# A change to a kernel

A Trainium2 kernel in Tile. Each change is traced through the code before it is run; then its result is given, and at the end why.

## The inputs

From the reference program:

~~~python
D_MODEL = 1024
BATCH = 1
SEQ = 512
DEPTH = 2
N_MIXERS = 4
EXPAND = 2
D_INNER = EXPAND * D_MODEL
EPS = 1e-6
SSD_HEAD_DIM = 64
SSD_HEADS = D_INNER // SSD_HEAD_DIM
SSD_GROUPS = 8
SSD_HPG = SSD_HEADS // SSD_GROUPS
SSD_STATE = 128
SSD_CONV = 5
SSD_CHUNK = 128
SSD_CONV_DIM = D_INNER + 2 * SSD_GROUPS * SSD_STATE
SSD_PROJ = D_INNER + SSD_CONV_DIM + 2 * SSD_HEADS
GLA_HEADS = 4
GLA_DK = D_MODEL // 2 // GLA_HEADS
GLA_DV = D_INNER // GLA_HEADS
GLA_RANK = 16
GLA_NORMALIZER = 16.0
GLA_CHUNK = 64
GLA_QK = GLA_HEADS * GLA_DK
GLA_PROJ = 2 * GLA_QK + 2 * D_INNER + 2 * GLA_RANK
HY_ORDER = 2
HY_SHORT = 3
HY_EMB = 33
HY_BANDS = (HY_EMB - 1) // 2
HY_FFN = 64
HY_INNER = 2
HY_FAST_PCT = 0.3
HY_SLOW_PCT = 1.5
HY_TARGET = 1e-2
HY_PROJ = (HY_ORDER + 2) * D_INNER
HY_FILT = 2 * HY_ORDER * D_INNER
ML_HEADS = 4
ML_DH = D_INNER // ML_HEADS
ML_DK = ML_DH // 2
ML_CONV = 5
ML_CHUNK = 64
ML_PROJ = 3 * D_INNER + 4 * ML_HEADS
DEPTH_2 = 1
CONV_CH = D_MODEL // 2
def setup_inputs(seed=0):
    out = dict(first_inputs(seed))
    for name, value in second_inputs(seed + 1).items():
        if name != "x":
            out[name + "_2"] = value
    return out
def setup_inputs(seed=0):
    import zlib
    import numpy as np
    out = dict(_drawn_inputs(seed))
    spreads = {}
    factors = {'ssd_d': 5.594,
     'ssd_gnorm': 3.005,
     'gla_norm': 3.199,
     'gla_b_gate': 8.0,
     'gla_onorm': 6.421,
     'norm_mix_g_2': 6.617,
     'conv_b_2': 4.364,
     'conv_ln_g_2': 7.59,
     'conv_ln_b_2': 8.0,
     'q_norm_g_2': 8.0,
     'kv_norm_g_2': 8.0,
     'norm_xattn_g_2': 8.0,
     'norm_mem_g_2': 8.0,
     'norm_mlp_g_2': 10.12,
     'final_norm_g_2': 7.969}
    for name, (base, spread) in spreads.items():
        noise = np.random.default_rng([zlib.crc32(name.encode()), seed]).standard_normal(out[name].shape)
        drawn = base * np.exp(spread * noise) if base else spread * noise
        out[name] = jnp.asarray(drawn.astype(out[name].dtype))
    for name, factor in factors.items():
        out[name] = (out[name] * factor).astype(out[name].dtype)
    return out
~~~

## The kernel

This version passes the check below. Parts that the changes do not touch are left out, as marked.

~~~python
import math
import numpy as np
from contextlib import ExitStack, contextmanager
from itertools import chain
import concourse.bass as bass
import concourse.tile as tile
from concourse import mybir
from concourse.masks import make_identity
from concourse._compat import with_exitstack
F32 = mybir.dt.float32
F32R = mybir.dt.float32r
I32 = mybir.dt.int32
# ... lines 13 to 15 left out
PSUM = bass.MemoryType.PSUM
DRAM = bass.MemoryType.DRAM
P = 128
S = 512
NT = 4
D = 1024
KD = 8
# ... lines 23 to 27 left out
class Cols:
    def __init__(self, kb, items):
        self.kb = kb
        self.at = {}
# ... lines 32 to 37 left out
        self.todo = [[] for _ in range(nt)]
# ... lines 39 to 46 left out
    def load(self):
        nc, kb = self.kb.nc, self.kb
# ... lines 49 to 53 left out
        for t, parts in enumerate(self.todo):
            used = max(o + m for o, m, _ in parts)
            ps = kb.psc.tile([P, P], F32, tag="sa", name="colps")
            nc.tensor.transpose(ps[:, :used], raw[:used, t, :], kb.ident[:used, :used])
            nc.scalar.copy(self.cols[:, t * P : t * P + used], ps[:, :used])
# ... lines 59 to 64 left out
    def tile(self, shape, dtype, tag, name):
        return self.pool.tile(shape, dtype, tag=tag, name=name, bufs=self.banks[tag])
class KB:
    def __init__(self, ctx, tc, I, out):
        self.tc, self.nc, self.I, self.out = tc, tc.nc, I, out
# ... lines 70 to 72 left out
        self.wraw = pool("wraw", 2)
        self.wsp = pool("wsp", WSP)
        self.act = pool("act", 1)
        self.pmm = pool("pmm", PMM, space=PSUM)
        self.dram = pool("dram", 1, space=DRAM)
        self.ident = self.const.tile([P, P], F32, name="ident")
        make_identity(nc, self.ident)
# ... lines 80 to 86 left out
    def small_banks(self, ctx, name, **banks):
        self.psc = PsumTags(ctx.enter_context(self.tc.tile_pool(name=name, bufs=1, space=PSUM)), **banks)
    def by_hand(self):
        return self.tc.manual_schedule(engines={self.nc.tensor.engine})
    def early(self):
        return self.tc.high_priority(offset=EARLY)
# ... lines 93 to 104 left out
    def split(self, v):
        nc = self.nc
        k, n = v.shape[1], v.shape[2]
        hi = self.wsp.tile([P, 1024], F32R, tag="wh", name="whi")[:, : k * n].rearrange("p (k n) -> p k n", n=n)
        lo = self.wsp.tile([P, 1024], F32R, tag="wl", name="wlo")[:, : k * n].rearrange("p (k n) -> p k n", n=n)
        with self.early():
            nc.scalar.copy(hi, v)
# ... lines 112 to 118 left out
    def drain(self, steps):
        for _ in steps:
            pass
    def chan(self, *a, **k):
        self.drain(self.chan_steps(*a, **k))
    def chan_steps(self, W, c0, m, emit, xh=None, xl=None, k=KD):
        xh = self.uh if xh is None else xh
        xl = self.ul if xl is None else xl
        n = xh.shape[2]
        per = 2048 // (k * P)
        for i0 in range(0, m, per):
            g = min(per, m - i0)
            raw = self.load_w(W[:, c0 + i0 * P : c0 + (i0 + g) * P], k)
            step = max(1, 1024 // (k * P))
            for j0 in range(0, g, step):
                gg = min(step, g - j0)
                hi, lo = self.split(raw[:, :, j0 * P : (j0 + gg) * P])
                for j in range(gg):
                    ps = self.pmm.tile([P, S], F32, tag="mm", name="mmps")
                    for kk in range(k):
                        self.mm3(ps[:, :n], hi[:, kk, j * P : (j + 1) * P], lo[:, kk, j * P : (j + 1) * P],
                                 xh[:, kk, :], xl[:, kk, :], kk == 0, kk == k - 1)
                        if kk == k - 1:
                            emit(i0 + j0 + j, ps[:, :n])
                        yield
    def tok(self, *a, **k):
        self.drain(self.tok_steps(*a, **k))
    def tok_steps(self, W, c0, emit, xh=None, xl=None, k=KD, width=256):
        xh = self.uh if xh is None else xh
        xl = self.ul if xl is None else xl
        nt = xh.shape[2] // P
        raw = self.load_w(W[:, c0 : c0 + width], k)
        q = max(1, 1024 // width)
        parts = []
        for k0 in range(0, k, q):
            parts.append(self.split(raw[:, k0 : min(k, k0 + q), :]))
        for t in range(nt):
            ps = self.pmm.tile([P, S], F32, tag="mm", name="mmps")
            for kk in range(k):
                hi, lo = parts[kk // q]
                self.mm3(ps[:, :width], xh[:, kk, t * P : (t + 1) * P], xl[:, kk, t * P : (t + 1) * P],
                         hi[:, kk % q, :], lo[:, kk % q, :], kk == 0, kk == k - 1)
                if kk == k - 1:
                    emit(t, ps[:, :width])
                yield
    def hilo(self, hi, lo, src, scale):
        nc = self.nc
        nc.scalar.activation(hi, src, AF.Copy, scale=scale) if not isinstance(scale, float) or scale != 1.0 else nc.scalar.copy(hi, src)
# ... lines 167 to 171 left out
    def sums(self, acc):
        nc = self.nc
        n = acc.shape[1] // P
        ps = self.psc.tile([P, NT, 2], F32, tag="sa", name="stps")
# ... lines 176 to 189 left out
    def row_bcast(self, rs, dst):
        nc = self.nc
        n = rs.shape[1]
        ps = self.psc.tile([P, S], F32, tag="sa", name="rbps")
        for j in range(n):
            nc.tensor.matmul(ps[:, j * P : (j + 1) * P], lhsT=rs[:, j : j + 1].to_broadcast([P, P]), rhs=self.ident,
                             start=True, stop=True)
        nc.scalar.copy(dst, ps[:, : n * P])
# ... lines 198 to 205 left out
    def norm(self, gname, name):
# ... lines 207 to 211 left out
        R = self.const.tile([P, S], F32, tag="R", name="R")
        self.row_bcast(rs, R)
        rh = self.const.tile([P, NT], F32, name=name + "h")
        self.nc.vector.tensor_scalar(out=rh, in0=rs, scalar1=0.5, scalar2=None, op0=ALU.mult)
        return rs, rh, R
    def load_x(self, x, gain, xtile):
# ... lines 218 to 221 left out
        row = [self.act.tile([1, S], F32, tag="nacc", name="xgain", bufs=2) for _ in range(2)]
# ... lines 223 to 228 left out
        for q in range(2):
            ps = self.psc.tile([P, S], F32, tag="sa", name="xgps")
            nc.tensor.matmul(ps, lhsT=self.ones[0:1, :], rhs=row[q], start=True, stop=True)
            g.append(ps)
        for t in range(NT):
            nc.scalar.activation(self.hT[:, 0:2, :], xt[t].rearrange("p (a b) -> p a b", b=S), AF.Square,
                                 accum_out=st[:, 0, t : t + 1])
# ... lines 236 to 238 left out
        for t in range(NT):
            ts = slice(t * P, (t + 1) * P)
            for q in range(2):
# ... lines 242 to 245 left out
                ps = self.psc.tile([P, 4, P], F32, tag="sb", name="xps")
                for k in range(4):
                    nc.tensor.transpose(ps[:, k, :], b[:, k * P : (k + 1) * P], self.ident)
                h, l = self.uh[:, 4 * q : 4 * q + 4, ts], self.ul[:, 4 * q : 4 * q + 4, ts]
                nc.scalar.copy(h, ps)
                nc.vector.tensor_tensor(out=l, in0=ps, in1=h.bitcast(F32), op=ALU.subtract)
        self.xt = xt
    def load_h(self):
        nc, xt = self.nc, self.xt
        for t in range(NT):
            for q in range(2):
                ps = self.psc.tile([P, 4, P], F32, tag="sb", name="xps")
                for k in range(4):
                    nc.tensor.transpose(ps[:, k, :], xt[t][:, (4 * q + k) * P : (4 * q + k + 1) * P], self.ident)
                nc.scalar.copy(self.hT[:, 4 * q : 4 * q + 4, t * P : (t + 1) * P], ps)
    def out_proj(self, *a, **k):
        self.drain(self.out_steps(*a, **k))
    def out_steps(self, W, r0, parts, m0=0, m1=KD, ahead=1):
        nc = self.nc
        ks = [(h, l, i) for h, l in parts for i in range(h.shape[1])]
        k = len(ks)
        per = 2048 // (k * P)
        per = min(per, m1 - m0)
        step = min(per, 1024 // (k * P))
        split, raw = {}, {}
        def weights(m):
            i0, j0 = (m - m0) // per, (m - m0) // step
            if i0 not in raw:
                c = m0 + i0 * per
                raw[i0] = self.load_w(W[r0 : r0 + k * P, c * P : (c + per) * P], k)
            if j0 not in split:
                o = (j0 * step - i0 * per) * P
                split[j0] = self.split(raw[i0][:, :, o : o + step * P])
            j = (m - m0) % step
            return (w[:, :, j * P : (j + 1) * P] for w in split[j0])
        groups = [range(m0, m0 + ahead)] + [range(m, m + 1) for m in range(m0 + ahead, m1)]
        for ms in groups:
            tiles = {}
            for kk, (yh, yl, i) in enumerate(ks):
                for m in ms:
                    hi, lo = weights(m)
                    if kk == 0:
                        tiles[m] = self.pmm.tile([P, S], F32, tag="mm", name="ops")
                    self.mm3(tiles[m], hi[:, kk, :], lo[:, kk, :], yh[:, i, :], yl[:, i, :], kk == 0, kk == k - 1)
                    if kk == k - 1:
                        nc.vector.tensor_tensor(out=self.hT[:, m, :], in0=tiles[m], in1=self.hT[:, m, :], op=ALU.add)
                    yield
def rope_tables(kb, tmp):
    nc, I = kb.nc, kb.I
# ... lines 295 to 324 left out
    kb.sin = kb.const.tile(shp, F32, name="rsin")
    kb.cos = kb.const.tile(shp, F32, name="rcos")
# ... lines 327 to 332 left out
class SSD:
    G = 8
    def __init__(self, kb):
        self.kb = kb
        self.nc = kb.nc
        I = kb.I
        self.W = I["ssd_w_in"][0]
        self.Wo = I["ssd_w_out"][0]
    def prepare(self, ctx):
        kb, nc, I = self.kb, self.nc, self.kb.I
        kb.small_banks(ctx, "ssdp", sa=2, sb=3)
# ... lines 344 to 350 left out
        kb, nc, c = self.kb, self.nc, self.p1
# ... lines 352 to 357 left out
        kb.gg = kb.const.tile([P, KD], F32, name="gg")
        nc.vector.tensor_tensor(out=kb.gg, in0=kb.cols.cols[:, a : a + KD], in1=kb.cols.cols[:, b : b + KD], op=ALU.mult)
    def steps(self):
        kb, nc, I = self.kb, self.nc, self.kb.I
# ... lines 362 to 369 left out
        for i, (sg, op) in enumerate(((1, ALU.is_ge), (-1, ALU.is_ge), (-1, ALU.is_gt), (1, ALU.is_gt))):
            nc.gpsimd.affine_select(out=tri[:, i, :], in_=tri[:, i, :], pattern=[[sg, P]], compare_op=op, fill=0.0,
# ... lines 372 to 375 left out
        ps = kb.pmm.tile([64, S], F32, tag="mm", name="dtps")
# ... lines 377 to 379 left out
        nc.scalar.copy(xc, ps)
        pt = kb.psc.tile([P, NT, 64], F32, tag="sb", name="dtt")
        for j in range(NT):
            nc.tensor.transpose(pt[:, j, :], xc[:, j * P : (j + 1) * P], kb.ident[:64, :64])
        wk = c.tile([P, 6, NT * 64], F32, tag="sa", name="stw")
# ... lines 385 to 387 left out
        nc.vector.tensor_tensor(out=r3(xd), in0=pt, in1=row(0), op=ALU.add)
        nc.scalar.activation(ta, xd, AF.Abs)
        nc.scalar.activation(ta, ta, AF.Exp, scale=-1.0)
        nc.scalar.activation(rows[:, 1, :], rows[:, 1, :], AF.Exp)
        nc.vector.tensor_scalar(out=tb, in0=ta, scalar1=2.0, scalar2=None, op0=ALU.add)
        nc.vector.reciprocal(tb, tb)
# ... lines 394 to 402 left out
        pc = kb.psc.tile([64, NT, P], F32, tag="sb", name="cumc")
# ... lines 404 to 408 left out
        nc.scalar.copy(cum, pc)
# ... lines 410 to 413 left out
        for i in range(2):
            ps = kb.psc.tile([P, NT, 64], F32, tag="sb", name="cumt")
# ... lines 416 to 418 left out
        pe = kb.psc.tile([P, NT, 64], F32, tag="sb", name="etps")
        nc.tensor.matmul(pe, lhsT=kb.ones, rhs=r3(la), start=True, stop=True)
        self.nlb, self.ec, self.wt, self.et = (c.tile([P, NT, 64], F32, name=nm) for nm in ("nlb", "ec", "wt", "etb"))
        nc.scalar.activation(self.ec, sums[0], AF.Exp)
        nc.scalar.activation(self.wt, sums[1], AF.Exp)
        nc.scalar.activation(self.et, pe, AF.Exp)
# ... lines 425 to 428 left out
    def conv(self, ct, ps, acc):
        kb, nc = self.kb, self.nc
# ... lines 431 to 434 left out
        nc.scalar.copy(xp[:, 2 : S + 2], ps)
        nc.scalar.activation(acc, xp[:, 2 : S + 2], AF.Identity, scale=w(2), bias=self.cw[:, 160 + ct : 161 + ct])
# ... lines 437 to 441 left out
    def project_xbc(self, g):
        kb, nc = self.kb, self.nc
# ... lines 444 to 450 left out
        kb.chan(self.W, 2048 + 2048 + 128 * g, 1, xbc("B", 16 + g))
        kb.chan(self.W, 2048 + 3072 + 128 * g, 1, xbc("C", 24 + g))
        kb.chan(self.W, 2048 + 256 * g, 2, xbc("x", 2 * g))
        return dict(g=g, B=outs["B", 0], C=outs["C", 0], x=[outs["x", 0], outs["x", 1]])
    def transposes(self, st):
        kb, nc = self.kb, self.nc
        xt = st["xt"] = self.p2.tile([P, NT, 256], F32, tag="xtok", name="xtok")
        bt = st["bt"] = self.p2.tile([P, NT, P], F32, tag="btok", name="btok", bufs=1)
        for src, dst in ((st["B"], bt), (st["x"][0], xt[:, :, 0:P]), (st["x"][1], xt[:, :, P:])):
            ps = kb.psc.tile([P, NT, P], F32, tag="sa", name="xtp")
            for t in range(NT):
                nc.tensor.transpose(ps[:, t, :], src[:, t * P : (t + 1) * P], kb.ident)
            nc.scalar.copy(dst, ps)
    def project_z(self, st):
        kb, nc = self.kb, self.nc
# ... lines 466 to 470 left out
        kb.tok(self.W, 256 * st["g"], z)
    def decays(self, st):
        kb, nc = self.kb, self.nc
        h0 = 4 * st["g"]
        st["m"] = []
        for h in range(4):
            es = []
            for d in range(2):
# ... lines 479 to 482 left out
                nc.gpsimd.affine_select(out=e, in_=e, pattern=[[0, NT], [sg, P]], compare_op=ALU.is_ge, fill=-BIG,
                                        base=0, channel_multiplier=-sg)
                for c in range(NT):
                    nc.scalar.activation(e[:, c, :], e[:, c, :], AF.Exp, bias=self.nlb[:, c, row : row + 1])
# ... lines 487 to 489 left out
    def scan_a(self, st):
        kb, nc = self.kb, self.nc
# ... lines 492 to 494 left out
        cb = kb.psc.tile([P, NT, P], F32, tag="sa", name="cbps")
# ... lines 496 to 498 left out
        nc.scalar.copy(cbs, cb)
        sa = st["sa"] = self.p1.tile([P, NT, S], F32, tag="sa", name="sa")
        def delta(c, d0, d1):
# ... lines 502 to 506 left out
            ps = kb.psc.tile([P, 2, 256], F32, tag="sa", name="dsps")
# ... lines 508 to 513 left out
        L = lambda c: sa[:, c, 0:256]
        Rr = lambda c: sa[:, c, 256:512]
        d0 = delta(0, 0, 1)
        nc.scalar.copy(L(1), d0[:, 0, :])
        d3 = delta(3, 1, 2)
        nc.scalar.copy(Rr(2), d3[:, 1, :])
# ... lines 520 to 527 left out
    def scan_b(self, st):
        kb, nc = self.kb, self.nc
        g, xt, C, sa, zs, ms = (st[k] for k in ("g", "xt", "C", "sa", "zs", "m"))
# ... lines 531 to 536 left out
        for c in range(NT):
# ... lines 538 to 541 left out
            cs = kb.psc.tile([P, 2, 256], F32, tag="sa" if end else "sb", name="csps")
            nc.tensor.matmul(cs[:, d0:d1, :], lhsT=C[:, c * P : (c + 1) * P],
                             rhs=sa[:, c, :].rearrange("p (d n) -> p d n", d=2)[:, d0:d1, :], start=True, stop=True)
# ... lines 545 to 552 left out
            yp = kb.psc.tile([P, 256], F32, tag="sb", name="yps")
# ... lines 554 to 559 left out
            nc.scalar.activation(ti[:, 0, :], y, AF.Square, accum_out=ss[:, c : c + 1])
        st["ss"] = ss
    def scan_c(self, st):
        kb, nc = self.kb, self.nc
# ... lines 564 to 571 left out
        for i in range(2):
            ps = kb.psc.tile([P, S], F32, tag="sb", name="ytp")
            for c in range(NT):
                nc.tensor.transpose(ps[:, c * P : (c + 1) * P], yg[:, c, i * P : (i + 1) * P], kb.ident)
            kb.hilo(yh[:, i, :], yl[:, i, :], ps, kb.cols("ssd_gnorm", 2 * g + i))
        return yh, yl
    def run(self):
        kb = self.kb
        with ExitStack() as ctx:
# ... lines 581 to 583 left out
            def out(g0, n, m0=0, m1=KD):
                kb.out_proj(self.Wo, g0 * 256, [ys[g] for g in range(g0, g0 + n)], m0, m1)
# ... lines 586 to 604 left out
class GLA:
    def __init__(self, kb):
        self.kb = kb
# ... lines 608 to 610 left out
    def prepare(self, ctx):
        kb, nc, I = self.kb, self.nc, self.kb.I
        kb.small_banks(ctx, "glap", sa=2, sb=3)
# ... lines 614 to 622 left out
        nc.vector.tensor_scalar(out=self.w2, in0=kb.ident, scalar1=1.0, scalar2=None, op0=ALU.add)
        self.low = c.tile([P, P], F32, name="low")
        nc.gpsimd.memset(self.low, 1.0)
        nc.gpsimd.affine_select(out=self.low, in_=self.low, pattern=[[-1, P]], compare_op=ALU.is_gt, fill=0.0,
                                base=0, channel_multiplier=1)
        self.rs, self.rh, self.R = kb.norm("gla_norm", "rs_gla")
# ... lines 629 to 633 left out
        ps = kb.pmm.tile([32, S], F32, tag="mm", name="glps")
# ... lines 635 to 638 left out
        nc.gpsimd.tensor_tensor(out=self.gl, in0=self.gl, in1=self.R[:32], op=ALU.mult)
    def gates(self, h):
        kb, nc = self.kb, self.nc
# ... lines 642 to 645 left out
        for d in range(2):
            b = kb.cols("gla_b_gate", 4 * d + h)
            ps = kb.psc.tile([P, S], F32, tag="sa", name="lgps")
            nc.tensor.matmul(ps, lhsT=self.wg[:, d, h * P : (h + 1) * P], rhs=self.gl, start=True, stop=True)
            nc.scalar.activation(e[:, d, :], ps, AF.Abs, bias=b)
            pss.append(ps)
        nc.scalar.activation(e, e, AF.Exp, scale=-1.0)
        nc.scalar.activation(e, e, AF.Ln, bias=1.0)
        for d in range(2):
# ... lines 655 to 673 left out
            nc.scalar.activation(w[:, o], w[:, o], AF.Exp, scale=1.0 / 16)
# ... lines 675 to 677 left out
    def project(self, h):
        kb, nc = self.kb, self.nc
        q = self.p1.tile([P, S], F32, tag="q", name="q")
        k = self.p1.tile([P, S], F32, tag="k", name="k")
        def ev(dst, sc):
            def f(i, ps):
                if h == 0:
                    nc.vector.tensor_scalar(out=dst, in0=ps, scalar1=sc, scalar2=None, op0=ALU.mult)
                    nc.gpsimd.tensor_tensor(out=dst, in0=dst, in1=self.R, op=ALU.mult)
                else:
                    nc.vector.scalar_tensor_tensor(out=dst, in0=ps, scalar=sc, in1=self.R, op0=ALU.mult, op1=ALU.mult)
            return f
        kb.chan(self.W, 128 * h, 1, ev(q, 128 ** -0.5))
        kb.chan(self.W, 512 + 128 * h, 1, ev(k, 1.0))
        cms, ws = self.gates(h)
        qg, kg = [], []
        for d in range(2):
            for src, sc, dst, nm in ((q, 1.0 / 16, qg, "qg"), (k, -1.0 / 16, kg, "kg")):
                t = self.p1.tile([P, S], F32, tag=f"{nm}{d}", name=nm)
                nc.scalar.activation(t, cms[d], AF.Exp, scale=sc)
# ... lines 698 to 700 left out
        def values(j):
            def vf(t, ps):
                nc.scalar.activation(v[:, t, 256 * j : 256 * (j + 1)], ps, AF.Copy, scale=self.rs[:, t : t + 1])
            kb.tok(self.W, 1024 + 512 * h + 256 * j, vf)
        kt = []
        for d in range(2):
            values(d)
            ps = kb.psc.tile([P, NT, P], F32, tag="sa", name="ktp")
            cs = range(0, 3) if d == 0 else range(1, 4)
            for c in cs:
                nc.tensor.transpose(ps[:, c, :], kg[d][:, c * P : (c + 1) * P], kb.ident)
            t = self.p1.tile([P, NT, P], F32, tag=f"kt{d}", name="kt")
            nc.scalar.copy(t[:, cs[0] : cs[-1] + 1, :], ps[:, cs[0] : cs[-1] + 1, :])
            kt.append(t)
        return dict(h=h, qg=qg, kg=kg, kt=kt, v=v, ws=ws)
    def project_z(self, st):
        kb, nc = self.kb, self.nc
        h = st["h"]
        zs = self.p1.tile([P, NT, S], F32, tag="zs", name="zs")
        for j in range(2):
# ... lines 721 to 725 left out
            kb.tok(self.W, 3072 + 512 * h + 256 * j, zf)
        st["zs"] = zs
    def scan_a(self, st):
        kb, nc = self.kb, self.nc
        h, qg, kg, kt, v, ws = (st[n] for n in ("h", "qg", "kg", "kt", "v", "ws"))
        aps = []
        for d in range(2):
            ps = kb.psc.tile([P, NT, P], F32, tag="sa", name="atp")
# ... lines 734 to 742 left out
        for i in range(3):
            for d in range(2):
                c, n = (i, i + 1) if d == 0 else (3 - i, 2 - i)
                ps = kb.psc.tile([P, S], F32, tag="sa", name="dsp")
# ... lines 747 to 756 left out
    def scan_b(self, st):
        kb, nc = self.kb, self.nc
        qg, v, zs, att, T = (st[n] for n in ("qg", "v", "zs", "att", "T"))
        yg = self.p1.tile([P, NT, S], F32, tag="yg", name="yg")
        for c in range(NT):
            cs = slice(c * P, (c + 1) * P)
            ps = kb.psc.tile([P, S], F32, tag="sb", name="op")
# ... lines 764 to 769 left out
            nc.scalar.activation(sq, ps, AF.Square, accum_out=ss[:, 0:1])
# ... lines 771 to 776 left out
    def scan_c(self, st):
        kb, nc, yg = self.kb, self.nc, st["yg"]
        outs = []
        for i2 in range(2):
            yh = self.p2.tile([P, 2, S], F32R, tag="yh", name="yh", bufs=2)
            yl = self.p2.tile([P, 2, S], F32R, tag="yl", name="yl", bufs=2)
            for i in range(2):
                ps = kb.psc.tile([P, S], F32, tag="sb", name="ytp")
                j = 2 * i2 + i
                for c in range(NT):
                    nc.tensor.transpose(ps[:, c * P : (c + 1) * P], yg[:, c, j * P : (j + 1) * P], kb.ident)
# ... lines 788 to 790 left out
    def run(self):
        kb = self.kb
        with ExitStack() as ctx:
            self.prepare(ctx)
            for h in range(4):
# ... lines 796 to 799 left out
                if h > 0:
                    kb.out_proj(self.Wo, (h - 1) * 512, parts, 0, cut)
                self.scan_b(st)
                if h == 3:
                    kb.out_proj(self.Wo, (h - 1) * 512, parts, cut, KD)
                parts = self.scan_c(st)
            kb.out_proj(self.Wo, 3 * 512, parts)
NEG = -3.0e38
NG0 = 6
NG1 = 8
class Stack:
    def __init__(self, tiles):
        self.tiles = tiles
# ... lines 813 to 816 left out
class Block:
    def __init__(self, kb):
        self.kb = kb
        self.nc = kb.nc
        self.W = kb.I["w_in_2"][0]
    def prepare(self, ctx):
        kb, nc, I = self.kb, self.nc, self.kb.I
        kb.small_banks(ctx, "blkp", sa=2, sb=2, so=1)
# ... lines 825 to 829 left out
        nc.gpsimd.affine_select(out=self.cb, in_=self.cb, pattern=[[-1, P]], compare_op=ALU.is_ge, fill=NEG,
                                base=0, channel_multiplier=1)
    def enter(self):
        kb, nc = self.kb, self.nc
        acc = [kb.act.tile([P, S], F32, tag="nacc", name="nacc", bufs=2) for _ in range(2)]
        for k in range(KD):
            kb.hilo(kb.uh[:, k, :], kb.ul[:, k, :], kb.hT[:, k, :], kb.gg[:, k : k + 1])
            kb.squares(kb.hT[:, k, :], acc[0], k == 0)
            kb.squares(kb.hT[:, k, :], acc[1], k == 0, kb.cols("final_norm", k))
        s1, s2 = kb.sums(acc[0]), kb.sums(acc[1])
        st = kb.const.tile([P, 4, NT], F32, name="enst")
        ms, r1, m2, r2 = (st[:, i, :] for i in range(4))
        nc.vector.tensor_scalar(out=ms, in0=s1, scalar1=1.0 / D, scalar2=EPS, op0=ALU.mult, op1=ALU.add)
        kb.power(r1, ms)
        nc.vector.tensor_tensor(out=m2, in0=r1, in1=r1, op=ALU.mult)
        nc.vector.tensor_tensor(out=m2, in0=s2, in1=m2, op=ALU.mult)
        nc.vector.tensor_scalar(out=m2, in0=m2, scalar1=1.0 / D, scalar2=EPS, op0=ALU.mult, op1=ALU.add)
        kb.power(r2, m2)
        nc.vector.tensor_tensor(out=r2, in0=r2, in1=r1, op=ALU.mult)
        self.R = kb.const.tile([P, S], F32, tag="R", name="R")
        kb.row_bcast(r2, self.R)
        R1 = kb.act.tile([P, S], F32, tag="nacc", name="R1", bufs=2)
        kb.row_bcast(r1, R1)
        with kb.later(400):
            for k in range(KD):
                nc.vector.scalar_tensor_tensor(out=kb.hT[:, k, :], in0=kb.hT[:, k, :], scalar=kb.cols("final_norm", k),
                                               in1=R1, op0=ALU.mult, op1=ALU.mult)
    def memory(self):
        kb, nc, I = self.kb, self.nc, self.kb.I
        ss = self.pb.tile([P, 4], F32, name="mss")
        self.mh = self.pb.tile([P, KD, 256], F32R, tag="ch", name="mh")
        self.ml = self.pb.tile([P, KD, 256], F32R, tag="cl", name="ml")
        self.xk = self.pb.tile([P, 4, 256], F32, name="xk")
        self.xv = self.pb.tile([P, 2, S], F32, name="xv")
        mt = kb.wraw.tile([P, 2, D], F32, tag="w", name="memt")
        nc.sync.dma_start(mt, I["mem_2"][0].rearrange("(t p) d -> p t d", p=P))
        for t in range(2):
            nc.scalar.activation(self.xv, mt[:, t, :].rearrange("p (k n) -> p k n", n=S), AF.Square, accum_out=ss[:, t : t + 1])
        nc.vector.tensor_scalar(out=ss[:, 0:2], in0=ss[:, 0:2], scalar1=1.0 / D, scalar2=EPS, op0=ALU.mult, op1=ALU.add)
        kb.power(ss[:, 2:4], ss[:, 0:2])
        for t in range(2):
            nc.vector.tensor_scalar(out=mt[:, t, :], in0=mt[:, t, :], scalar1=ss[:, 2 + t : 3 + t], scalar2=None, op0=ALU.mult)
        for k in range(KD):
            ps = kb.psc.tile([P, 256], F32, tag="sa", name="mtp")
            for t in range(2):
                nc.tensor.transpose(ps[:, t * P : (t + 1) * P], mt[:, t, k * P : (k + 1) * P], kb.ident)
            kb.hilo(self.mh[:, k, :], self.ml[:, k, :], ps, kb.cols("norm_mem", k))
# ... lines 877 to 887 stand in the diff
        def fa(i, ps):
            nc.gpsimd.memset(z[:, 0:30], 0.0)
            nc.vector.tensor_tensor(out=z[:, 30:], in0=ps, in1=self.R, op=ALU.mult)
        def fg(i, ps):
            if j < 1:
                g = self.pa.tile([P, S], F32, tag="PT", name="cg", bufs=2)
            elif j < 3:
                g = kb.act.tile([P, S], F32, tag="nacc", name="cg", bufs=2)
            else:
                g = self.pb.tile([P, S], F32, tag="cg", name="cg")
            nc.vector.tensor_tensor(out=g, in0=ps, in1=self.R, op=ALU.mult)
            nc.scalar.activation(g, g, AF.Tanh, scale=0.5)
            nc.vector.scalar_tensor_tensor(out=z[:, 30:], in0=g, scalar=1.0, in1=z[:, 30:], op0=ALU.add, op1=ALU.mult)
            self.conv_tile(j, z)
        yield from kb.chan_steps(W, 128 * j, 1, fa)
        yield from kb.chan_steps(W, 512 + 128 * j, 1, fg)
    def project(self):
        kb, nc, I, W = self.kb, self.nc, self.kb.I, self.W
        self.cq = self.pa.tile([P, 3, S], F32, tag="kt", name="cq")
        self.ckv = self.pa.tile([P, 2, S], F32, tag="vt", name="ckv")
        def lat(dst):
            return lambda i, ps: nc.vector.tensor_tensor(out=dst[:, i, :], in0=ps, in1=self.R, op=ALU.mult)
        kb.chan(W, 1024, 3, lat(self.cq))
        kb.chan(W, 1408, 2, lat(self.ckv))
        raw = kb.wraw.tile([P, KD, 32], F32, tag="w", name="krraw")
        nc.sync.dma_start(raw, W[:, 1664:1696].rearrange("(k p) n -> p k n", p=P))
        hi, lo = kb.split(raw)
        ps = kb.pmm.tile([32, S], F32, tag="mm", name="krps")
        for k in range(KD):
            kb.mm3(ps, hi[:, k, :], lo[:, k, :], kb.uh[:, k, :], kb.ul[:, k, :], k == 0, k == KD - 1)
        self.kr = self.pa.tile([32, S], F32, tag="PT", name="kr", bufs=2)
        nc.vector.tensor_tensor(out=self.kr, in0=ps, in1=self.R[:32], op=ALU.mult)
    def gates(self, i0, n):
        kb, nc = self.kb, self.nc
        def f(i, ps):
            if i0 + i < NG1:
                g = self.p1.tile([P, S], F32, tag="gt", name="gt", bufs=NG1)
            else:
                g = self.pb.tile([P, S], F32, tag="gt", name="gt", bufs=16 - NG1)
            nc.vector.tensor_tensor(out=g, in0=ps, in1=self.R, op=ALU.mult)
            nc.scalar.activation(g, g, AF.Tanh, scale=0.5)
            self.gt[i0 + i] = g
        return kb.chan_steps(self.W, 1696 + P * i0, n, f)
    def conv_tile(self, j, z):
        kb, nc = self.kb, self.nc
        if j == 0:
# ... lines 934 to 937 left out
        acc = self.ca[j] = (self.p1 if j < 3 else self.pb).tile([P, S], F32, name=f"cacc{j}")
        w = lambda i: self.cw[:, 4 * i + j : 4 * i + j + 1]
        nc.scalar.activation(acc, z[:, 30:], AF.Identity, scale=w(30), bias=kb.cols("conv_b_2", j))
# ... lines 941 to 943 left out
    def conv_norm(self):
        kb, nc = self.kb, self.nc
        sm = self.pb.tile([P, S], F32, tag="cg", name="csum")
# ... lines 947 to 949 left out
        ps = kb.psc.tile([P, S], F32, tag="sa", name="cmps")
        nc.tensor.matmul(ps, lhsT=kb.ones, rhs=sm, start=True, stop=True)
# ... lines 952 to 957 left out
        R = self.pb.tile([P, S], F32, tag="cg", name="Rln")
        kb.row_bcast(rs, R)
# ... lines 960 to 963 left out
        self.ch = self.pb.tile([P, 4, S], F32R, tag="ch", name="ch")
        self.cl = self.pb.tile([P, 4, S], F32R, tag="cl", name="cl")
        for j in range(4):
            c = self.ca[j]
            nc.vector.tensor_tensor(out=c, in0=c, in1=R, op=ALU.mult)
            th = self.pb.tile([P, S], F32, tag="zp", name="lnth", bufs=2)
            nc.scalar.activation(th, c, AF.Tanh, scale=gb[:, j : j + 1], bias=gb[:, 4 + j : 5 + j])
            nc.scalar.activation(c, c, AF.Identity, scale=gb[:, j : j + 1], bias=gb[:, 4 + j : 5 + j])
            nc.vector.scalar_tensor_tensor(out=c, in0=th, scalar=1.0, in1=c, op0=ALU.add, op1=ALU.mult)
            kb.hilo(self.ch[:, j, :], self.cl[:, j, :], c, 1.0)
    def latents(self):
        kb, nc, I = self.kb, self.nc, self.kb.I
# ... lines 976 to 982 left out
        h, l = (self.p1.tile([P, 3, S], F32R, tag=t, name="latq") for t in ("oh", "ol"))
# ... lines 984 to 987 left out
        for j in range(3):
            def f(t, ps, j=j):
                nc.scalar.activation(qf[:, t, 256 * j : 256 * (j + 1)], ps, AF.Copy, scale=rqs[:, t : t + 1])
            kb.tok(I["w_uq_2"][0], 256 * j, f, xh=h, xl=l, k=3)
        h, l = (Stack([self.p1.tile([P, S], F32R, tag="gt", name="latkv", bufs=NG1) for _ in range(2)]) for _ in range(2))
# ... lines 993 to 995 left out
        for j in range(4):
# ... lines 997 to 1000 left out
            kb.tok(I["w_ukv_2"][0], 256 * j, f, xh=h, xl=l, k=2)
        ps = kb.psc.tile([P, NT, 32], F32, tag="sa", name="krtp")
        for t in range(NT):
            nc.tensor.transpose(ps[:, t, :], self.kr[:, t * P : (t + 1) * P], kb.ident[:32, :32])
# ... lines 1005 to 1017 left out
        ps = kb.psc.tile([96, S], F32, tag="sa", name="krp")
        for t in range(NT):
            nc.tensor.matmul(ps[64:96, t * P : (t + 1) * P], lhsT=kro[:, t, :], rhs=kb.ident, start=True, stop=True)
        for i in range(2):
            nc.scalar.copy(self.kT[i][64:96, :], ps[64:96, :])
# ... lines 1023 to 1034 left out
    def softmax(self, ps, n, dst):
        nc = self.nc
        mx = self.p1.tile([P, 3], F32, tag="smx", name="smx", bufs=4)
        nc.vector.tensor_reduce(out=mx[:, 0:1], in_=ps, axis=mybir.AxisListType.X, op=ALU.max, negate=True)
        nc.scalar.activation(dst, ps, AF.Exp, bias=mx[:, 0:1], accum_out=mx[:, 1:2])
        nc.vector.reciprocal(mx[:, 2:3], mx[:, 1:2])
        nc.scalar.activation(dst, dst, AF.Copy, scale=mx[:, 2:3])
    def attend(self, fill):
        kb, nc = self.kb, self.nc
        self.oh = self.p1.tile([P, 4, S], F32R, tag="oh", name="oh")
        self.ol = self.p1.tile([P, 4, S], F32R, tag="ol", name="ol")
        qT, prob, op = {}, {}, {}
        def other(n):
            for _ in range(n):
                next(fill, None)
        def turn(h):
            if h > 7:
                return
            qT[h] = self.pa.tile([96, S], F32, tag="qT", name="qT", bufs=2)
            for src, dst in ((self.qt, qT[h]), (self.kt, self.kT[h % 2][0:64, :])):
                n = dst.shape[0]
                ps = kb.psc.tile([96, S], F32, tag="sb", name="qtp")
                for t in range(NT):
                    nc.tensor.transpose(ps[:n, t * P : (t + 1) * P], src[:, t, h, :], kb.ident)
                nc.scalar.copy(dst, ps[:n])
        def score(h, i):
            if h > 7:
                return
            n = (i + 1) * P
            ps = kb.psc.tile([P, S], F32, tag="sa", name="scp")
            nc.tensor.matmul(ps[:, :n], lhsT=qT[h][:, i * P : (i + 1) * P], rhs=self.kT[h % 2][:, :n], start=True, stop=True)
            nc.vector.tensor_tensor(out=ps[:, i * P : n], in0=ps[:, i * P : n], in1=self.cb, op=ALU.add)
            prob[h, i] = self.pa.tile([P, n], F32, tag=f"P{i}", name="P", bufs=2)
            self.softmax(ps[:, :n], n, prob[h, i])
        def value(h, js):
            out = []
            for j in js:
                ps = kb.psc.tile([P, S], F32, tag="sb", name="ptp")
                for i in range(j, NT):
                    nc.tensor.transpose(ps[:, i * P : (i + 1) * P], prob[h, i][:, j * P : (j + 1) * P], kb.ident)
                pt = self.pa.tile([P, S], F32, tag="PT", name="PT", bufs=2)
                nc.scalar.copy(pt[:, j * P :], ps[:, j * P :])
                out.append((j, pt))
            return out
        def weigh(h, pts):
            hp, hh = h // 2, h % 2
            if hp not in op:
                op[hp] = kb.psc.tile([P, S], F32, tag="so", name="ops")
            for j, pt in pts:
                nc.tensor.matmul(op[hp][64 * hh : 64 * hh + 64, j * P :], lhsT=self.vt[:, j, h, :], rhs=pt[:, j * P :],
                                 start=j == 0, stop=j == NT - 1)
            if hh == 1 and pts[-1][0] == NT - 1:
                kb.hilo(self.oh[:, hp, :], self.ol[:, hp, :], op[hp], 1.0)
        with kb.by_hand():
            turn(0)
            other(2)
            turn(1)
            other(2)
            for h in range(-1, 8):
                score(h + 1, 0)
                score(h + 1, 1)
                if h >= 0:
                    p = value(h, (0, 1))
                other(3)
                if h >= 0:
                    weigh(h, p)
                    p = value(h, (2, 3))
                other(2)
                score(h + 1, 2)
                score(h + 1, 3)
                if h >= 0:
                    weigh(h, p)
                other(2)
                turn(h + 3)
                other(2)
    def merge(self):
        kb, nc, I = self.kb, self.nc, self.kb.I
        mh, ml = kb.uh, kb.ul
        def fm(i, ps):
            g = self.gt[8 + i]
            nc.vector.scalar_tensor_tensor(out=g, in0=g, scalar=1.0, in1=ps, op0=ALU.add, op1=ALU.mult)
        def fc(i, ps):
            g = self.gt[i]
            nc.vector.scalar_tensor_tensor(out=g, in0=g, scalar=1.0, in1=ps, op0=ALU.add, op1=ALU.mult)
            nc.gpsimd.tensor_tensor(out=g, in0=g, in1=self.gt[8 + i], op=ALU.add)
            kb.hilo(mh[:, i, :], ml[:, i, :], g, 0.5)
        kb.chan(I["w_mla_out_2"][0], 0, KD, fm, xh=self.oh, xl=self.ol, k=4)
        kb.chan(I["w_conv_out_2"][0], 0, KD, fc, xh=self.ch, xl=self.cl, k=4)
        kb.out_proj(I["w_out_2"][0], 0, [(mh, ml)])
    def cross(self):
# ... lines 1125 to 1150 stand in the diff
        r2 = self.pc.tile([P, NT], F32, name="r2")
        nc.vector.tensor_tensor(out=r2, in0=rs, in1=rs, op=ALU.mult)
        ht = self.pc.tile([P, NT, D], F32, name="ht")
        fg = self.pc.tile([P, D], F32, name="fg")
        nc.scalar.dma_start(fg, I["final_norm_g_2"].partition_broadcast(P))
        for t in range(NT):
            for q in range(2):
                ps = kb.psc.tile([P, S], F32, tag="sb", name="htp")
                for j in range(4):
                    nc.tensor.transpose(ps[:, j * P : (j + 1) * P], kb.hT[:, 4 * q + j, t * P : (t + 1) * P], kb.ident)
                nc.scalar.copy(ht[:, t, q * S : (q + 1) * S], ps)
        W1, W2 = I["w_mlp1_2"][0], I["w_mlp2_2"][0]
        def up(q):
            fh = self.pc.tile([P, KD, S], F32R, tag="fh", name="ffh", bufs=2)
            fl = self.pc.tile([P, KD, S], F32R, tag="fl", name="ffl", bufs=2)
            def f(i, ps):
                r = self.pc.tile([P, S], F32, tag="rl", name="rl", bufs=2)
                nc.scalar.activation(r, ps, AF.Relu)
                nc.vector.tensor_tensor(out=r, in0=r, in1=r, op=ALU.mult)
                kb.hilo(fh[:, i, :], fl[:, i, :], r, 1.0)
            kb.chan(W1, 1024 * q, KD, f)
            return fh, fl
        def down(q, ff):
            for n in range(4):
                def f(t, ps, n=n):
                    o = ht[:, t, 256 * n : 256 * (n + 1)]
                    nc.vector.scalar_tensor_tensor(out=o, in0=ps, scalar=r2[:, t : t + 1], in1=o, op0=ALU.mult, op1=ALU.add)
                    if q == 3 and n == 3:
                        self.finish(t, ht, fg)
                kb.tok(W2[1024 * q : 1024 * (q + 1), :], 256 * n, f, xh=ff[0], xl=ff[1])
        prev = None
        for q in range(4):
            cur = up(q)
            if prev is not None:
                down(q - 1, prev)
            prev = cur
        down(3, prev)
    def finish(self, t, ht, fg):
        kb, nc = self.kb, self.nc
        ss = self.pc.tile([P, 2], F32, tag="fss", name="fss", bufs=2)
        sq = self.pc.tile([P, D], F32, tag="rl", name="fsq", bufs=2)
        nc.scalar.activation(sq, ht[:, t, :], AF.Square, accum_out=ss[:, 0:1])
        nc.vector.tensor_scalar(out=ss[:, 0:1], in0=ss[:, 0:1], scalar1=1.0 / D, scalar2=EPS, op0=ALU.mult, op1=ALU.add)
        nc.gpsimd.tensor_tensor(out=ss[:, 1:2], in0=ss[:, 0:1], in1=kb.mhalf[:, 0:1], op=ALU.pow)
        nc.vector.scalar_tensor_tensor(out=ht[:, t, :], in0=ht[:, t, :], scalar=ss[:, 1:2], in1=fg, op0=ALU.mult, op1=ALU.mult)
        nc.sync.dma_start(kb.out[t * P : (t + 1) * P, :], ht[:, t, :])
    def run(self):
        kb = self.kb
        with ExitStack() as ctx:
            self.prepare(ctx)
            self.gt = {}
            with ExitStack() as cx:
                self.pa = cx.enter_context(kb.tc.tile_pool(name="blkA", bufs=1))
                self.enter()
                self.project()
                kb.drain(self.conv_in(0))
                self.latents()
                kb.drain(self.gates(0, 2))
                fill = chain(self.conv_in(1), self.gates(2, NG0 - 2), self.conv_in(2), self.gates(NG0, NG1 - NG0))
                self.attend(fill)
                kb.drain(fill)
            self.pb = ctx.enter_context(kb.tc.tile_pool(name="blkB", bufs=1))
            kb.drain(self.conv_in(3))
# ... lines 1214 to 1220 stand in the diff
        with ExitStack() as ctx:
            kb.small_banks(ctx, "mlpp", sa=2, sb=3)
            self.pc = ctx.enter_context(kb.tc.tile_pool(name="blkC", bufs=1))
            self.mlp()
def rows(ap):
    return ap.rearrange("(t p) -> t p", p=P)
@with_exitstack
def kernel_body(ctx: ExitStack, tc: tile.TileContext, I: dict, out: bass.AP):
    kb = KB(ctx, tc, I, out)
    items = [
        ("ssd_conv_w", I["ssd_conv_w"][0].rearrange("j (t p) -> (j t) p", p=P), 160),
        ("ssd_conv_b", rows(I["ssd_conv_b"][0]), 32),
        ("ssd_gnorm", rows(I["ssd_gnorm"][0]), 16),
        ("gla_norm", rows(I["gla_norm"][0]), 8),
        ("gla_b_gate", I["gla_b_gate"][0].rearrange("d (t p) -> (d t) p", p=P), 8),
        ("gla_onorm", rows(I["gla_onorm"][0]), 4),
        ("final_norm", rows(I["final_norm"]), 8),
        ("norm_mix", rows(I["norm_mix_g_2"][0]), 8),
        ("conv_b_2", rows(I["conv_b_2"][0]), 4),
        ("ln_g", rows(I["conv_ln_g_2"][0]), 4),
        ("ln_b", rows(I["conv_ln_b_2"][0]), 4),
        ("q_norm", rows(I["q_norm_g_2"][0]), 3),
        ("kv_norm", rows(I["kv_norm_g_2"][0]), 2),
        ("norm_xattn", rows(I["norm_xattn_g_2"][0]), 8),
        ("norm_mem", rows(I["norm_mem_g_2"][0]), 8),
        ("norm_mlp", rows(I["norm_mlp_g_2"][0]), 8),
        ("conv_w_2", I["conv_w_2"][0].rearrange("j (t p) -> (j t) p", p=P), 124),
    ]
    kb.cols = Cols(kb, items)
    SSD(kb).run()
    GLA(kb).run()
    Block(kb).run()
_INS = ["x", "ssd_norm", "ssd_w_in", "ssd_conv_w", "ssd_conv_b", "ssd_dt_bias", "ssd_a_log", "ssd_d", "ssd_gnorm",
        "ssd_w_out", "gla_norm", "gla_w_in", "gla_w_gate", "gla_b_gate", "gla_onorm", "gla_w_out", "final_norm",
        "mem_2", "positions_2", "norm_mix_g_2", "w_in_2", "conv_w_2", "conv_b_2", "conv_ln_g_2", "conv_ln_b_2",
        "w_conv_out_2", "q_norm_g_2", "w_uq_2", "kv_norm_g_2", "w_ukv_2", "w_mla_out_2", "w_out_2", "norm_xattn_g_2",
        "norm_mem_g_2", "w_xq_2", "w_xkv_2", "w_xo_2", "norm_mlp_g_2", "w_mlp1_2", "w_mlp2_2", "final_norm_g_2"]
def kernel(**inputs):
    import concourse.bacc as _bacc
    from concourse.bass_utils import run_bass_kernel_spmd as _run
    nc = _bacc.Bacc("TRN2", target_bir_lowering=False, num_devices=1)
    arrays, aps = {}, {}
    for name in _INS:
        a = np.ascontiguousarray(inputs[name])
        arrays[f"in_{name}_dram"] = a
        aps[name] = nc.dram_tensor(f"in_{name}_dram", a.shape, mybir.dt.from_np(a.dtype), kind="ExternalInput").ap()
    out = nc.dram_tensor("out_0_dram", (S, D), F32, kind="ExternalOutput").ap()
# ... lines 1268 to 1271 left out
~~~

## The check

Each version is built for the chip and then run in the instruction-level simulator with its race detector on. The run must end, and the outputs must be finite and agree with the reference within bounds. A version can fail by a data race, a semaphore race, a deadlock, NaN or inf, wrong values, a read of memory that it has not written, or a refusal by the build. The simulator fills memory that was never written with NaN and refuses most reads of bytes that still belong to an earlier tile. Tile gives a tile its slot at its first write; tiles of one tag take their slots in the order in which the code first writes them, while other ready work may be reordered; a deadlock over slots is found when the kernel is built.

## Change 1, to the kernel above

~~~diff
--- before.py
+++ after.py
@@ -877,11 +877,10 @@
     def memory_keys(self):
         kb, nc = self.kb, self.nc
         kb.chan(kb.I["w_xkv_2"][0], 0, 4, lambda i, ps: nc.scalar.copy(self.xk[:, i, :], ps), xh=self.mh, xl=self.ml)
-    def memory_values(self):
-        kb, nc = self.kb, self.nc
-        for j in range(2):
-            kb.tok(kb.I["w_xkv_2"][0], 512 + 256 * j,
-                   lambda t, ps, j=j: nc.scalar.copy(self.xv[:, t, 256 * j : 256 * (j + 1)], ps), xh=self.mh, xl=self.ml)
+    def memory_values(self, j):
+        kb, nc = self.kb, self.nc
+        return kb.tok_steps(kb.I["w_xkv_2"][0], 512 + 256 * j,
+                            lambda t, ps: nc.scalar.copy(self.xv[:, t, 256 * j : 256 * (j + 1)], ps), xh=self.mh, xl=self.ml)
     def conv_in(self, j):
         kb, nc, W = self.kb, self.nc, self.W
         z = (self.p1 if j < 3 else self.pb).tile([P, 30 + S], F32, tag="zp", name="zp", bufs=2)
@@ -1125,26 +1124,71 @@
         kb, nc, I = self.kb, self.nc, self.kb.I
         _, _, R = kb.norm("norm_xattn", "rs_x")
         xq = self.pb.tile([P, 4, S], F32, tag="ch", name="xq")
-        kb.chan(I["w_xq_2"][0], 0, 4, lambda i, ps: nc.vector.scalar_tensor_tensor(
-            out=xq[:, i, :], in0=ps, scalar=128.0 ** -0.5, in1=R, op0=ALU.mult, op1=ALU.mult))
         oh = self.p1.tile([P, 4, S], F32R, tag="oh", name="xoh")
         ol = self.p1.tile([P, 4, S], F32R, tag="ol", name="xol")
-        for h in range(4):
-            pt = [kb.psc.tile([P, S], F32, tag="sb", name="xptp") for _ in range(2)]
-            for i in range(NT):
-                ps = kb.psc.tile([P, 256], F32, tag="sa", name="xsp")
-                nc.tensor.matmul(ps, lhsT=xq[:, h, i * P : (i + 1) * P], rhs=self.xk[:, h, :], start=True, stop=True)
-                pb = self.pb.tile([P, 256], F32, tag="xP", name="xP", bufs=2)
-                self.softmax(ps, 256, pb)
-                for j in range(2):
-                    nc.tensor.transpose(pt[j][:, i * P : (i + 1) * P], pb[:, j * P : (j + 1) * P], kb.ident)
-            op = kb.pmm.tile([P, S], F32, tag="mm", name="xop")
+        fill = chain(kb.chan_steps(I["w_xq_2"][0], 0, 4, lambda i, ps: nc.vector.scalar_tensor_tensor(
+            out=xq[:, i, :], in0=ps, scalar=128.0 ** -0.5, in1=R, op0=ALU.mult, op1=ALU.mult)), self.memory_values(1),
+            kb.out_steps(I["w_xo_2"][0], 0, [(oh, ol)], ahead=3))
+        prob, pt = {}, {}
+        def other(n):
+            for _ in range(n):
+                next(fill, None)
+        def score(h, i):
+            if h > 3:
+                return
+            ps = kb.psc.tile([P, 2, 256], F32, tag="sa", name="xsp")
             for j in range(2):
-                ptS = self.pb.tile([P, S], F32, tag="gt", name="xPT", bufs=16 - NG1)
-                nc.scalar.copy(ptS, pt[j])
-                nc.tensor.matmul(op, lhsT=self.xv[:, j, h * P : (h + 1) * P], rhs=ptS, start=j == 0, stop=j == 1)
+                c = (2 * i + j) * P
+                nc.tensor.matmul(ps[:, j, :], lhsT=xq[:, h, c : c + P], rhs=self.xk[:, h, :], start=True, stop=True)
+            pb = prob[h, i] = self.pb.tile([P, 2, 256], F32, tag="gt", name="xP", bufs=16 - NG1)
+            mx = self.pb.tile([P, 3, 2], F32, name="xmx", bufs=4)
+            nc.vector.tensor_reduce(out=mx[:, 0, :], in_=ps, axis=mybir.AxisListType.X, op=ALU.max, negate=True)
+            for j in range(2):
+                nc.scalar.activation(pb[:, j, :], ps[:, j, :], AF.Exp, bias=mx[:, 0, j : j + 1], accum_out=mx[:, 1, j : j + 1])
+            nc.vector.reciprocal(mx[:, 2, :], mx[:, 1, :])
+            for j in range(2):
+                nc.vector.tensor_scalar(out=pb[:, j, :], in0=pb[:, j, :], scalar1=mx[:, 2, j : j + 1], scalar2=None, op0=ALU.mult)
+        def turn(h, i):
+            if i == 0:
+                pt[h] = [kb.psc.tile([P, S], F32, tag="sb", name="xptp") for _ in range(2)]
+            for j in range(2):
+                c = (2 * i + j) * P
+                for m in range(2):
+                    nc.tensor.transpose(pt[h][m][:, c : c + P], prob[h, i][:, j, m * P : (m + 1) * P], kb.ident)
+            if i == 1:
+                for m in range(2):
+                    t = self.pb.tile([P, S], F32, tag="gt", name="xPT", bufs=16 - NG1)
+                    nc.scalar.copy(t, pt[h][m])
+                    pt[h][m] = t
+        def weigh(h):
+            op = kb.psc.tile([P, S], F32, tag="so", name="xop")
+            for m in range(2):
+                nc.tensor.matmul(op, lhsT=self.xv[:, m, h * P : (h + 1) * P], rhs=pt[h][m], start=m == 0, stop=m == 1)
             kb.hilo(oh[:, h, :], ol[:, h, :], op, 1.0)
-        kb.out_proj(I["w_xo_2"][0], 0, [(oh, ol)])
+        with kb.by_hand():
+            other(10)
+            score(0, 0)
+            score(0, 1)
+            other(6)
+            for h in range(3):
+                other(2)
+                turn(h, 0)
+                score(h + 1, 0)
+                other(2)
+                turn(h, 1)
+                score(h + 1, 1)
+                other(2)
+                if h > 0:
+                    weigh(h - 1)
+                other(10 if h == 2 else 2)
+            turn(3, 0)
+            other(3)
+            turn(3, 1)
+            weigh(2)
+            other(3)
+            weigh(3)
+            other(6)
+        kb.drain(fill)
     def mlp(self):
         kb, nc, I = self.kb, self.nc, self.kb.I
         rs, _, _ = kb.norm("norm_mlp", "rs_m")
@@ -1214,7 +1258,7 @@
             self.memory()
             kb.drain(self.gates(NG1, 16 - NG1))
             self.memory_keys()
-            self.memory_values()
+            kb.drain(self.memory_values(0))
             self.conv_norm()
             self.merge()
             self.cross()
~~~

### Trace

1. The diff, hunk by hunk.
 - `memory_values` takes `j` and returns a `tok_steps` generator over weight columns 512+256j. It reads `self.mh`/`self.ml` (pool `pb`, tags `ch`/`cl`) and writes `self.xv[:, t, 256j:256(j+1)]`.
 - In `cross`, `fill` chains the `xq` projection, `memory_values(1)` and `out_steps(..., ahead=3)`.
 - `score` uses PSUM tag `sa` as `[P,2,256]`, `pb` tag `gt` for `xP`, and a small `xmx` with 4 buffers.
 - `turn` uses PSUM tag `sb` twice and `gt` for `xPT`. `weigh` moves from `mm` to `so`.
 - The whole section stands under `kb.by_hand()`, for TensorE.
 - `run` calls `memory_values(0)` alone before `conv_norm`.

2. Steps in `fill`. The `xq` part has m=4, k=8, so 32 yields; head n is emitted at yield 8(n+1). `memory_values(1)` has nt = 256//128 = 2 and k=8, so 16 yields, numbers 33 to 48. `out_steps` has k=4, per=4, step=2; its first group of three m gives 12 yields, then five groups of 4, so 32 more.

3. Are the `xq` heads written before `score`? `other(10)` passes yield 8, so head 0 exists for `score(0, ...)`. `other(6)` reaches 16: head 1. Trip h=0 reads head 1 at yields 18 and 20, and ends at 24: head 2. Trip h=1 reads head 2 at 26 and 28, and ends at 32: head 3. Trip h=2 reads head 3 at 34 and 36. Closed by "emit" standing before the `yield` in `chan_steps`.

4. Is `xv` complete at each `weigh`? `weigh(0)` at yield 30 reads columns 0:128 and `weigh(1)` at yield 38 reads 128:256, both from `memory_values(0)`. `other(10 if h == 2 else 2)` takes 38 to 48, the last yield of `memory_values(1)`. `weigh(2)` and `weigh(3)` come after it. In traced order the bytes are there.

5. Are `oh`/`ol` written before `out_steps` reads them? Yields 49 to 51 use kk=0 (head 0, done). Yields 52 to 54 use kk=1 after `weigh(2)`. `weigh(3)` stands before `other(6)`, which does kk=2 and kk=3. Closed.

6. `gt` slots, 16 − 8 = 8. First writes in order: P00, P01, P10, T0a, T0b, P11, P20, T1a, then T1b, P21, P30, T2a and T2b. T0 was last read in `weigh(0)`, in trip h=1, and T2 is written in trip h=2. P31 is first written after the last read of P11 in `turn(1,1)`, and T3a/T3b after those of P20 and T1a in `turn(2,0)` and `weigh(1)`. The block's old gates were last read in `merge`. No cycle here.

7. PSUM. `[P,2,256]` in fp32 is 2048 bytes, one bank. The Trainium skill's PSUM page says a start flag clears bits, not data, over a bank and its quadrants; each half of `ps` is a complete single matmul, so clearing loses no partial sum. `pt` likewise holds only transposes. In `weigh` the m=0 and m=1 matmuls are adjacent in one `so` bank, which `attend` has finished with. `sb=2` holds one pair; `turn(h, 1)` copies both out before the next `turn(h+1, 0)`. `ahead=3` needs three `mm` tiles; the value of `PMM` is left out, so that is not judged.

8. Operands. `tensor_reduce` reads one PSUM tensor, keeps dims `[P,2]` and reduces the 256; `mx[:, 0, :]` is `[P,2]`. Each `mx[:, 0, j : j + 1]` is `[P,1]`. `reciprocal` reads both accumulators after the two Exp writes. `tensor_scalar` works in SBUF. All legal.

9. Who holds the bytes of `mh` and `ml` when `memory_values(1)` reads them? They come from `self.mh = self.pb.tile([P, KD, 256], F32R, tag="ch", name="mh")` and the same with `cl`. The pool is `tile_pool(name="blkB", bufs=1)` and neither call gives `bufs`, so each tag has one slot. `conv_norm` then takes `self.ch = self.pb.tile([P, 4, S], F32R, tag="ch", name="ch")` and `self.cl` with `cl`. `cross` takes `xq` with tag `ch` as well. The first-write order on `ch` is therefore mh, ch, xq.

10. Before the change the last readers of `mh` were in `self.memory_values()`, ahead of `self.conv_norm()`, so its release could happen before `ch` was first written. Now half of the readers are yields 33 to 48 of `fill`, run inside `cross`. Could the scheduler bring those matmuls forward, ahead of `conv_norm`? `with kb.by_hand():` calls `manual_schedule(engines={self.nc.tensor.engine})`, which keeps the TensorE instructions in written order. Before yield 33 that order has `score(0, 0)`, whose matmul has `lhsT=xq[:, h, c : c + P]`.

11. The cycle follows. A tile is released only after all its accessors. `xq` needs the `ch` slot after `self.ch` is released, and `self.ch` needs it after `mh` is released. `mh` needs the matmuls of `memory_values(1)`. Those stand on TensorE behind `score(0, 0)`, which waits for `xq`. In addition, `self.ch` feeds the `fc` projection in `merge`, whose matmuls precede `cross`. With one slot, nothing can break this.

12. Might this appear instead as a read of another tile's data? That would need `ch` to be written over `mh` while a reader is outstanding. Slot allocation waits for the release, and the release depends on every accessor, so the first write of `self.ch` never gets its slot. The failure is a wait for ever, found in the build.

13. Weighing. Steps 3 to 8 found no fault; the one certain fault is the single `ch` slot (and `cl` in the same way) held by `mh` across `conv_norm`, `merge` and the `xq` reads. It is met while slots are scheduled, before anything is simulated. The forecast is a deadlock over slots.

Verdict before the run: it deadlocks (chance of passing: 3 in 100).

### Result

The version deadlocked.

~~~text
DeadlockException: Deadlock detected!
Tile ch_11152 (needed by I-11159, InstTensorCopy from kernel.py::166) is waiting for a slot of tag 'ch' (without tag= or offset=, a tile's tag is its name) of pool 'blkB' (bufs=1); all of that tag's slots are held by mh_10610.
Tile whi_11472 (needed by I-11474, InstTensorCopy from kernel.py::111) is waiting for a slot of tag 'wh' of pool 'wsp' (bufs=4); all of that tag's slots are held by whi_11316, whi_11354, whi_11394, whi_11432.
Tile wraw_11594 (needed by I-11595, InstDMACopy from kernel.py::103) is waiting for a slot of tag 'w' of pool 'wraw' (bufs=2); all of that tag's slots are held by wraw_11470, wraw_11532.
If the tiles on a line above must be live at the same time, raise bufs= for their tag or give some of them another tag.
  line 1312, in kernel: with tile.TileContext(nc, schedule_with_timeline_sim=True) as tc:
~~~

## Trying a fix

Steps 9 to 11 found this: ch_11152 waits for tag 'ch' of 'blkB' (bufs=1), held by mh_10610; the whi and wraw lines follow from it. The repair writes `self.ch` first, `mh` after `merge`, and moves `xq` off `ch`, adding no SBUF.

~~~diff
--- before.py
+++ after.py
@@ -1124,9 +1124,9 @@
         kb, nc, I = self.kb, self.nc, self.kb.I
         _, _, R = kb.norm("norm_xattn", "rs_x")
-        xq = self.pb.tile([P, 4, S], F32, tag="ch", name="xq")
+        xq = [self.p1.tile([P, S], F32, tag="gt", name="xq", bufs=NG1) for _ in range(4)]
         oh = self.p1.tile([P, 4, S], F32R, tag="oh", name="xoh")
         ol = self.p1.tile([P, 4, S], F32R, tag="ol", name="xol")
         fill = chain(kb.chan_steps(I["w_xq_2"][0], 0, 4, lambda i, ps: nc.vector.scalar_tensor_tensor(
-            out=xq[:, i, :], in0=ps, scalar=128.0 ** -0.5, in1=R, op0=ALU.mult, op1=ALU.mult)), self.memory_values(1),
+            out=xq[i], in0=ps, scalar=128.0 ** -0.5, in1=R, op0=ALU.mult, op1=ALU.mult)), self.memory_values(1),
             kb.out_steps(I["w_xo_2"][0], 0, [(oh, ol)], ahead=3))
         prob, pt = {}, {}
@@ -1140,5 +1140,5 @@
             for j in range(2):
                 c = (2 * i + j) * P
-                nc.tensor.matmul(ps[:, j, :], lhsT=xq[:, h, c : c + P], rhs=self.xk[:, h, :], start=True, stop=True)
+                nc.tensor.matmul(ps[:, j, :], lhsT=xq[h][:, c : c + P], rhs=self.xk[:, h, :], start=True, stop=True)
             pb = prob[h, i] = self.pb.tile([P, 2, 256], F32, tag="gt", name="xP", bufs=16 - NG1)
             mx = self.pb.tile([P, 3, 2], F32, name="xmx", bufs=4)
@@ -1256,10 +1256,10 @@
             self.pb = ctx.enter_context(kb.tc.tile_pool(name="blkB", bufs=1))
             kb.drain(self.conv_in(3))
+            kb.drain(self.gates(NG1, 16 - NG1))
+            self.conv_norm()
+            self.merge()
             self.memory()
-            kb.drain(self.gates(NG1, 16 - NG1))
             self.memory_keys()
             kb.drain(self.memory_values(0))
-            self.conv_norm()
-            self.merge()
             self.cross()
         with ExitStack() as ctx:
~~~

The order on `ch` and `cl` becomes conv tile, then memory tile, with no successor, so `memory_values(1)` may read late. `xq` takes four of the eight `p1` slots of tag `gt`, whose gates `merge` has finished with. Step counts of `fill` stay as traced. Remaining risks are a `PMM` below three for `ahead=3`, a left-out line that needs the old order, and a fault the first deadlock hid. A pass is likely. Chance of passing: 86 in 100.

The patched version passed the check.

The run confirms the new order on `ch` and `cl`, room for `xq` in the `gt` slots of `p1`, and enough `mm` slots for `ahead=3`; the patched version was not run on a chip. The patch cures the fault and keeps all of `fill`. It gives up the chance for `memory`, `memory_keys` and `memory_values(0)` to overlap `conv_norm` up to its first write of `self.ch` and the `fm` projection of `merge`; in the kernel before the change, `self.ch` and so the `fc` projection already waited for all readers of `mh`. No run tested the two moves apart.

## Why change 1 failed

Tile frees a slot only after every accessor of its tile, wherever the code writes the last one; that rule is Tile's, and the single slot is the code's. Before the change both value halves were drained ahead of `conv_norm`, so each reader of `mh` and `ml` preceded the next first write on its tag. The shared tags were safe through that order.

On a chip. The build stops while the instructions are being ordered, so no program exists and nothing reaches a chip.

The trace in hindsight. The forecast of the trace was right. Step 9 decided it with the first-write order on one slot, and step 11 closed the cycle; both hold. The counts of step 2, the 8 `gt` slots and `other(10 if h == 2 else 2)` running from 38 to 48 hold when recounted. Step 10 rests on what `manual_schedule` does, which is not printed. The cycle does not need it: the weight splits of `memory_values(1)` take tag `wh` behind those of `merge`, whose `fc` projection needs `self.ch`. The trace missed that leg. Step 1 is too wide where it puts the whole section under `kb.by_hand()`: `fill` has 80 steps, 60 are taken inside, and `kb.drain(fill)` takes the last 20 outside. The cycle does not touch those. Step 7 left `PMM` unjudged; the patched version keeps `ahead=3` and passes, so its doubt is answered.

To carry over. When a producer or reader is deferred into a later filler generator, list every tile it still reads and check whether enough tiles of the same tag are first written in between that one of them needs the slot still held. That closes a cycle only where the deferred work must itself wait for the new tile or its consumer, so check for such a wait through data, through a held engine order and through the slots of other shared tags, such as those of the weights.
